# A change to a kernel

A Trainium2 kernel in raw Bass. Each change is traced through the code before it is run; then its result is given, and at the end why.

## The inputs

From the reference program:

~~~python
D_MODEL = 1024
BATCH = 1
SEQ = 512
DEPTH = 2
DEC_BATCH = 8
DEC_SEQ = 1
PAST_LEN = 1024
PAGE_SIZE = 128
N_MIXERS = 2
N_SWA_LAYERS = (DEPTH + 1) // 2
N_SSM_LAYERS = DEPTH // 2
HEAD_DIM = 64
N_HEADS = D_MODEL // HEAD_DIM
N_KV_HEADS = 4
GQA_GROUP = N_HEADS // N_KV_HEADS
WINDOW = 128
ATTN_BLOCK = WINDOW
CACHE_WIN = min(WINDOW, PAST_LEN)
PROMPT_WIN = min(WINDOW, SEQ)
SSM_GROUP = 16
N_SSM_GROUPS = D_MODEL // SSM_GROUP
SSM_STATE = 64
D_FF = 2816
CONV_W = 3
RMS_EPS = 1e-6
DT_MIN = 1e-3
DT_MAX = 1e-1
kernel_name = "swa_sink_s5_convffn_hybrid_step"
F32 = jnp.float32
~~~

The reference program's inputs, by name, type and shape:

~~~text
x_prompt: float32 [1, 512, 1024]
x_sample: float32 [8, 1, 1024]
cache_k: float32 [1, 8, 128, 4, 64]
cache_v: float32 [1, 8, 128, 4, 64]
state_ssm_re: float32 [1, 8, 64, 64]
state_ssm_im: float32 [1, 8, 64, 64]
state_conv: float32 [2, 8, 2, 5632]
norm_mix: float32 [2, 1024]
norm_ffn: float32 [2, 1024]
w_qkv: float32 [1, 1024, 1536]
w_o: float32 [1, 1024, 1024]
q_norm: float32 [1, 64]
k_norm: float32 [1, 64]
sinks: float32 [1, 16]
ssm_a_re: float32 [1, 64, 64]
ssm_a_im: float32 [1, 64, 64]
ssm_log_dt: float32 [1, 64]
ssm_b_re: float32 [1, 64, 64, 16]
ssm_b_im: float32 [1, 64, 64, 16]
ssm_c_re: float32 [1, 64, 16, 64]
ssm_c_im: float32 [1, 64, 16, 64]
ssm_d: float32 [1, 1024]
w_glu: float32 [1, 1024, 2048]
w_up: float32 [2, 1024, 5632]
conv_w: float32 [2, 3, 5632]
conv_b: float32 [2, 5632]
w_down: float32 [2, 2816, 1024]
~~~

## The kernel

This version passes the check below. Parts that the changes do not touch are left out, as marked.

~~~python
import math
from contextlib import ExitStack
import concourse.bass as bass
from concourse import mybir
ALU = mybir.AluOpType
ACT = mybir.ActivationFunctionType
AX = mybir.AxisListType
F32 = mybir.dt.float32
F32R = mybir.dt.float32r
BF16 = mybir.dt.bfloat16
P = 128
D, SEQ, NS = 1024, 512, 8
TOK = SEQ + NS
HALF = TOK // 2
KT = D // P
FF, F2 = 2816, 5632
NPAIR = FF // P // 2
HEADS, HD, KVH = 16, 64, 4
# ... lines 19 to 32 left out
for _l in range(2):
    if _l:
        STAGES.append(("glu", "wglu", 0, 16, KT))
    for _h in range(2):
        STAGES.append((f"up{_l}{_h}", "wup", (_l * 2 + _h) * 2 * NPAIR, 2 * NPAIR, KT))
        STAGES.append((f"dn{_l}{_h}", "wdn", (_l * 2 + _h) * KT, KT, NPAIR))
BASE, _u = {}, 0
for _s in STAGES:
    BASE[_s[0]] = _u
# ... lines 42 to 54 left out
def trunk_program(nc, i, o):
    with ExitStack() as ctx:
# ... lines 57 to 70 left out
        w_raw, w_hi, w_lo, w_end = [], [], [], []
        for b in range(2):
            for group, name, dt in ((w_raw, "w_raw", F32), (w_hi, "w_hi", F32R), (w_lo, "w_lo", F32R)):
                t, off = place(f"{name}{b}", NPAIR * P, dt)
# ... lines 75 to 78 left out
        hid_hi, D0 = place("hid_hi", NPAIR * TOK, F32R)
        hid_lo, _ = place("hid_lo", NPAIR * TOK, F32R)
# ... lines 81 to 183 left out
        KQ = NPAIR // 2
        MW, XW2 = KQ * P, KQ * HALF
# ... lines 186 to 193 left out
        ws_hi = [place(f"ws_hi{n}", MW, F32R, at=W_AT + 4 * MW * n)[0] for n in range(3)]
        ws_lo = [place(f"ws_lo{n}", MW, F32R, at=W_AT + 4 * MW * (3 + n))[0] for n in range(3)]
        t_sum = [place(f"t_sum{n}", HALF, at=(W_AT + 24 * MW, W_AT + 24 * MW + 1056, SQ0 + 8 * MW)[n])[0]
                 for n in range(3)]
        w_sum = [place(f"w_sum{n}", MW, at=SQ0 + 4 * MW * n)[0] for n in range(2)]
        assert W_AT + 24 * MW + 2112 <= nc.sbuf_usable_end and SQ0 + 8 * MW + 1040 <= SQS + 4 * TOK
# ... lines 200 to 227 left out
        hi_done, lo_done = sem("w_hi_done"), sem("w_lo_done")
# ... lines 229 to 250 left out
        def pair_base(g):
            return BASE[f"dn1{g // 4}"] + 2 * (g % 4)
# ... lines 253 to 290 left out
        def _(sp):
            def load_tile(stage, n, b):
                name, w, row, _, kt = INFO[stage]
                u = BASE[stage] + 2 * n + b
                sp.wait_ge(lo_done, u + 1)
# ... lines 296 to 300 left out
                sp.dma_start(w_raw[b][:, 0:kt * P], src).then_inc(w_in[b], 16)
# ... lines 302 to 361 left out
            sp.wait_ge(units_done, BASE["dn01"] + 2)
# ... lines 363 to 384 left out
            sp.wait_ge(units_done, BASE["glu"] + 2)
# ... lines 386 to 391 left out
            for h in range(2):
# ... lines 393 to 398 left out
                if h == 0:
# ... lines 400 to 404 left out
                    g = slice(CH * (KT - 1), CH * KT)
# ... lines 406 to 427 left out
            for s in ("up10", "dn10", "up11", "dn11"):
                load_stage(s)
            conv_out(1)
            for m in range(KT - 1):
                sp.wait_ge(evac, BASE["dn11"] + m + 3)
# ... lines 433 to 436 left out
            sp.wait_ge(evac, BASE["dn11"] + KT + 2)
# ... lines 438 to 440 left out
        def _(pool):
# ... lines 442 to 483 left out
            def cmul(o_re, o_im, a_re, a_im, b_re, b_im, conj=False, temps=None):
# ... lines 485 to 492 left out
                after(tt(o_re, t0, t1, ALU.add if conj else ALU.subtract))
                tt(t0, a_im, b_re, ALU.mult)
                after(tt(t1, a_re, b_im, ALU.mult))
                after(tt(o_im, t0, t1, ALU.subtract if conj else ALU.add))
# ... lines 497 to 510 left out
            def grow(t, lev, dst, src, n, j, conj=False):
                r4 = t[:].rearrange("p (q r n) -> p q r n", q=JQ, r=2)
                o, a = slice(dst * GC, (dst + n) * GC), slice(src * GC, (src + n) * GC)
# ... lines 514 to 531 left out
            def pad_queries(p):
                pool.wait_ge(evac, 2 + (8, 12)[p])
                for e in range(2):
                    r = slice(64 * e, 64 * e + 64)
# ... lines 536 to 571 left out
            def double_angles(lev, c):
                n = 1 << lev
                m = min(GP, P // n)
                q = slice(c * m, (c + 1) * m)
# ... lines 576 to 592 left out
                    grow(t, lev, dst, src, n, j, True)
                pool.dma_start(c_scr[j], t[:]).then_inc(sem(f"c_out{j % 2}"), 16)
                for lev, first, last in E_CHUNKS[j]:
                    for c in range(first, last):
                        double_angles(lev, c)
            for b in range(2):
                pool.wait_ge(sem(f"c_out{b}"), 16 * NJ // 2)
            for ri in range(2):
                pool.dma_start(e_scr.rearrange("j p (r n) -> r p j n", r=2)[ri],
                               e_all[:, ri * GP * NC:(ri + 1) * GP * NC].rearrange("p (j n) -> p j n", j=NJ)
                               ).then_inc(sem("e_out"), 16)
            def block_diagonals(j):
                d = ccd_view(j)
                c4 = cc[:].rearrange("p (r q c) -> p q r c", r=2, q=GP)
                for e in range(2):
                    r = slice(64 * e, 64 * e + 64)
                    after(pool.tensor_copy(d[r, :, :, e, :], c4[r, JQ * j:JQ * (j + 1)]))
                pool.sem_inc(sem("ccd_done"), 1)
            for h in range(2):
                after(pool.memset(ccd[h][:], 0.0))
            for j in range(NJ):
                block_diagonals(j)
            pool.wait_ge(sem("e_out"), 32)
            after(pool.memset(sel_w, 0.0))
            pool.memset(sel_w[:, 112:112 + GC], 1.0 / D).then_inc(sem("sel_made"), 1)
            pool.wait_ge(hid_ready, 2 * NPAIR)
            pool.wait_ge(crow_done, 44)
            u3 = u_in[:].rearrange("p (g c) -> p g c", g=GROUPS)
            pool.memset(u3[:, :, 0:NS], 0.0)
            pool.memset(u3[:, :, NS + NC:UW], 0.0).then_inc(sem("u_zeroed"), 1)
            def u_tile(k):
                pool.wait_ge(sem(f"h_out{k % 2}"), 16 * (k // 2 + 1))
                for s in range(SPG, CH):
                    gather(pool, k, s).then_inc(sem(f"u_late{k}"), 16)
                g = slice(CH * k, CH * (k + 1))
                pool.dma_start(u3[0:GC, g, 0:NS], h3[:, g, SEQ:TOK]).then_inc(sem(f"u_late{k}"), 16)
                pool.dma_start(u3[P - GC:P, g, NS + NC:UW], h3[:, g, SEQ:TOK]).then_inc(sem(f"u_late{k}"), 16)
            for k in range(KT - 1):
                u_tile(k)
            pool.wait_ge(units_done, BASE["glu"] + 2)
            for h in range(2):
                pool.memset(toep[:, h * CH * 512:(h + 1) * CH * 512], 0.0).then_inc(sem("toep_zeroed"), 1)
            x4 = xst[:].rearrange("p (q r c) -> p q r c", q=GP, r=2)
            for b in range(2):
                pool.wait_ge(sem(f"h_out{b}"), 8 * KT)
            pool.wait_ge(sem("rstd_u_done"), 1)
            pool.memset(x4[:, :, :, NS:NS + 1], 0.0)
            h4 = h0[:].rearrange("p (r q n) -> p r q n", r=2, q=GP)
            for ri in range(2):
                ins = pool.tensor_copy(x4[:, :, ri, 0:NS], h4[:, ri])
            ins.then_inc(sem("x_seeded"), 1)
            f3 = x_fin[:].rearrange("p (q r) -> p q r", r=2)
            for j in range(NJ):
                z = zst[j % 2][:].rearrange("p (r q c) -> p r q c", r=2, q=JQ)
                e = [t[:].rearrange("p (q c) -> p q c", q=JQ) for t in rots[j % ROTS]]
                t0 = ptmp[:, 0:JQ * 64].rearrange("p (q c) -> p q c", q=JQ)
                t1 = ptmp[:, JQ * 64:JQ * 128].rearrange("p (q c) -> p q c", q=JQ)
                out = x4[:, JQ * j:JQ * (j + 1), :, NS + 1:NS + 1 + NC]
                pool.wait_ge(sem("z_done"), j + 1)
                tt = pool.tensor_tensor
                tt(t0, z[:, 0], e[0], ALU.mult)
                after(tt(t1, z[:, 1], e[1], ALU.mult))
                after(tt(out[:, :, 0, :], t0, t1, ALU.subtract))
                tt(t0, z[:, 1], e[0], ALU.mult)
                after(tt(t1, z[:, 0], e[1], ALU.mult))
                tt(out[:, :, 1, :], t0, t1, ALU.add).then_inc(sem("x_done"), 1)
                pool.wait_ge(sem("x_done"), j + 1)
                pool.tensor_copy(f3[:, JQ * j:JQ * (j + 1)].rearrange("p q (r o) -> p q r o", o=1),
# ... lines 661 to 666 stand in the diff
                act.wait_ge(w_in[b], 8 * (u - b) + 16)
                act.wait_ge(units_done, u + 1)
                act.activation(w_hi[b][:, 0:kt * P], w_raw[b][:, 0:kt * P], ACT.Copy).then_inc(hi_done, 1)
            def norm_in(n, k, b, slots=2):
                if not (n == 0 and isinstance(k, int) and k < 2):
                    act.wait_ge(sqs_done, n * KT + k + 1 - slots)
                last = n == 2 and isinstance(k, int) and k == KT - 1
                if n != 2 or last:
                    act.activation(sq[b][:], tiles(x, k), ACT.Square).then_inc(sq_done, 1)
                if n in HX_NORM:
                    act.activation(tiles(hx_hi, k), tiles(x, k), ACT.Copy,
                                   scale=gains[:, bass.ds(n * KT + k, 1)]).then_inc(hx_hi_done, 1)
                if n == 2:
                    act.wait_ge(sem("e_out"), 32)
                    g = gains[:, bass.ds(n * KT + k, 1)]
                    act.activation(hg[:, bass.ds(k * TOK, SEQ)].rearrange("p (s c) -> p s c", s=CH),
                                   by_step(x[:, bass.ds(k * TOK, SEQ)]), ACT.Copy, scale=g)
                    act.activation(hg[:, bass.ds(k * TOK + SEQ, NS)], x[:, bass.ds(k * TOK + SEQ, NS)],
                                   ACT.Copy, scale=g).then_inc(sem("h_done"), 1)
                    if not last:
                        act.activation(sq[b][:], tiles(x, k), ACT.Square).then_inc(sq_done, 1)
            def norm_sd(n):
                act.wait_ge(stat_done, n + 1)
                if n == 2:
                    act.activation(rstd2, ps[:, 0, 0:UW], ACT.Sqrt, bias=eps[:]).then_inc(sd_done, 1)
                else:
                    act.activation(halves(sq[0][:]), stat_at(n), ACT.Sqrt, bias=eps[:]).then_inc(sd_done, 1)
            def stage(name, work, begin=0):
                n = INFO[name][3] // 2
                kt = INFO[name][4]
                nxt = ORDER.index(name) + 1
                k_next = STAGES[nxt][4] if nxt < len(STAGES) else None
                def body(it, k):
                    for b in range(2):
                        u = BASE[name] + 2 * it + b
                        waits_norm = name in NORM_OF and isinstance(it, int) and it == 0 and b == 0
                        if waits_norm and name != "qkv":
                            act.activation(first_out[:, 1 + int(name[2]):2 + int(name[2])], eps[:], ACT.Sqrt)
                        if k and name not in ("dn01", "glu"):
                            split(u + 2, b, k)
                        if waits_norm:
                            norm_sd(NORM_OF[name])
                        if name == "glu":
                            work(it, b, u, k)
                        else:
                            work(it, b, u)
                        if k and name == "dn01":
                            split(u + 2, b, k)
                first = n - 1 if name in ("qkv", "dn01") else 1 if name[:2] == "up" else 0
                for it in range(begin, first):
                    body(it, kt)
                if first < n - 1:
                    with act.Fori(first, n - 1) as it:
                        body(it, kt)
                body(n - 1, k_next)
            act.wait_ge(sem("eps_set"), 1)
            act.activation(first_out[:, 0:1], eps[:], ACT.Square)
            act.wait_ge(sem("gains_in"), 16)
            for k in range(KT):
                act.wait_ge(sem(f"x_in{k // 2 * 2}"), 16)
                act.activation(tiles(hx_hi, k), tiles(x, k), ACT.Copy,
                               scale=gains[:, k:k + 1]).then_inc(hx_hi_done, 1)
                if k in (1, 3):
                    split(k // 2, k // 2, KT)
            for k in range(KT):
                if k >= 2:
                    act.wait_ge(sqs_done, k - 1)
                act.activation(sq[k % 2][:], tiles(x, k), ACT.Square).then_inc(sq_done, 1)
# ... lines 735 to 829 left out
            NPR = HEADS // 2
            for j in range(NPR):
# ... lines 832 to 837 left out
                if j + 1 < NPR:
# ... lines 839 to 841 left out
                if j + 1 < NPR:
# ... lines 843 to 848 left out
            def a0_hi(g):
                u = pair_base(g)
                act.wait_ge(w_in[0], 8 * u + 16)
                act.wait_ge(units_done, u + 1)
                act.activation(w_hi[0][:, 0:2 * MW], w_raw[0][:, 0:2 * MW], ACT.Copy).then_inc(hi_done, 1)
            def l1_hi(g):
                act.wait_ge(sem("l_done"), 2 * g)
                act.activation(w_hi[0][:, 2 * MW:NPAIR * P], w_raw[0][:, 2 * MW:NPAIR * P],
                               ACT.Copy).then_inc(sem("s_hi"), 1)
            def a1_hi(g):
                u = pair_base(g) + 1
                act.wait_ge(w_in[1], 8 * (u - 1) + 16)
                act.wait_ge(units_done, u + 1)
                act.activation(w_hi[1][:, MW:NPAIR * P], w_raw[1][:, MW:NPAIR * P], ACT.Copy).then_inc(hi_done, 1)
            def s_hi(n, g):
                act.wait_ge(sem("s_sum"), 4 * g + n)
                if n == 1 and g % 4 == 0:
                    act.wait_ge(units_done, pair_base(g) + 2)
                if g:
                    act.wait_ge(sem("prod_done"), 5 * (g - 1) + PROD_AT[n])
                dst = w_hi[1][:, 0:MW] if n == 1 else ws_hi[n - 2][:]
                act.activation(dst, w_sum[0 if n in (1, 3) else 1][:], ACT.Copy).then_inc(sem("s_hi"), 1)
            def up_low_high(half, up):
                base = BASE[f"up1{half}"]
                def body(it, kind):
                    for b in range(2):
# ... lines 875 to 878 left out
                        if not (isinstance(it, int) and it == NPAIR - 1):
# ... lines 880 to 894 left out
                with act.Fori(KQ + 1, NPAIR - 1) as it:
                    body(it, "high")
                body(NPAIR - 1, "high")
            def ffn(layer, half):
                tb = 44 * layer
                hb = (2 * layer + half) * NPAIR
# ... lines 901 to 934 left out
                if layer == 1:
# ... lines 936 to 938 left out
                    hid_hi_of(NPAIR - 1)
                    for p in range(KT // 2):
# ... lines 941 to 950 left out
                        elif half == 0:
                            for b in range(2):
                                split(BASE["up11"] + b, b, KT)
                    return
                stage(f"up{layer}{half}", up)
                hid_hi_of(NPAIR - 1)
# ... lines 957 to 1019 left out
        def _(dve):
# ... lines 1021 to 1026 left out
            def split(u, b, kt):
                dve.wait_ge(hi_done, u + 1)
                dve.tensor_tensor(w_lo[b][:, 0:kt * P], w_raw[b][:, 0:kt * P],
                                  w_hi[b][:, 0:kt * P].bitcast(F32), ALU.subtract).then_inc(lo_done, 1)
            def norm_in(n, k, b, first=False):
# ... lines 1032 to 1037 left out
                if n in HX_NORM:
                    dve.wait_ge(hx_hi_done, HX_NORM[n] * KT + k + 1)
                    dve.scalar_tensor_tensor(tiles(hx_lo, k), tiles(x, k), gains[:, bass.ds(n * KT + k, 1)],
                                             tiles(hx_hi, k).bitcast(F32), ALU.mult,
                                             ALU.subtract).then_inc(hx_ready, 1)
# ... lines 1043 to 1046 left out
            def stage(name, take, work=None, begin=0):
# ... lines 1048 to 1051 left out
                def body(it, k):
                    for b in range(2):
                        u = BASE[name] + 2 * it + b
# ... lines 1055 to 1079 left out
            dve.sem_inc(lo_done, 2)
            dve.sem_inc(evac, 2)
            dve.wait_ge(sem("gains_in"), 16)
            for k in range(KT):
                dve.wait_ge(sem(f"x_in{k // 2 * 2}"), 16)
                dve.wait_ge(hx_hi_done, k + 1)
                dve.scalar_tensor_tensor(tiles(hx_lo, k), tiles(x, k), gains[:, k:k + 1],
                                         tiles(hx_hi, k).bitcast(F32), ALU.mult,
                                         ALU.subtract).then_inc(hx_ready, 1)
# ... lines 1089 to 1109 left out
            def cmul(out, a_r, a_i, src, n, at=0):
# ... lines 1111 to 1115 left out
                after(tt(o4[:, 0], t4[:, 0], t4[:, 1], ALU.subtract))
# ... lines 1117 to 1119 left out
            def angles():
# ... lines 1121 to 1127 left out
                after(ts(prm[:, 7 * GP:9 * GP], prm[:, 5 * GP:7 * GP], MAGIC, None, ALU.subtract))
# ... lines 1129 to 1135 left out
            def powers(levels):
# ... lines 1137 to 1142 left out
                for lev in levels:
# ... lines 1144 to 1147 left out
                    after(tt(pv[:, lev, 0], m, m2, ALU.subtract))
            def factor():
# ... lines 1150 to 1162 left out
                after(tt(pk[13], pk[14], pk[15], ALU.subtract))
# ... lines 1164 to 1261 left out
            def attn_out(j, part):
# ... lines 1263 to 1271 left out
                else:
                    dve.wait_ge(sem("o_hi"), j + 1)
                    tt(tiles(op_lo, j)[:, 0:SEQ], o, tiles(op_hi, j)[:, 0:SEQ].bitcast(F32),
                       ALU.subtract).then_inc(op_ready, 1)
# ... lines 1276 to 1280 left out
                if j < WIDE_DVE:
                    dve.wait_ge(sem("recip"), j + 1)
                    if j:
                        dve.wait_ge(sem("r_turned"), j)
                    wide, r = wide_of(j)
                    dve.tensor_copy(wide, r).then_inc(sem("r_wide"), 1)
            def sample_max():
                dve.wait_ge(sem("s_st_done"), 1)
                dve.wait_ge(sem("s_rstd"), 1)
                after(dve.tensor_reduce(s_soft[:, 0:1], s_st[:], AX.X, ALU.max))
                ts(s_soft[:, 1:2], s_soft[:, 0:1], s_soft[:, 7:8], nsink_row[:], ALU.mult,
                   ALU.min).then_inc(sem("s_maxed"), 1)
            def sample_norm():
                dve.wait_ge(sem("s_exp"), 1)
                after(tt(s_soft[:, 4:5], s_soft[:, 2:3], s_soft[:, 3:4], ALU.add))
                after(dve.reciprocal(s_soft[:, 5:6], s_soft[:, 4:5]))
                ts(s_pr[:], s_pr[:], s_soft[:, 5:6], None, ALU.mult).then_inc(sem("s_pr_done"), 1)
            def sample_out():
                dve.wait_ge(sem("pT_even"), 5)
                sc = s_st[:].rearrange("p (n k e g) -> p e k g n", n=NS, k=2, e=2)
                hi, lo = [t[:].rearrange("p (k g t) -> p k g t", k=2, g=4)[:, :, :, SEQ:TOK] for t in (op_hi, op_lo)]
                for e in range(2):
                    r = slice(64 * e, 64 * e + 64)
                    ins = dve.tensor_copy(hi[r], sc[r, e])
                after(ins)
                for e in range(2):
                    r = slice(64 * e, 64 * e + 64)
                    ins = tt(lo[r], sc[r, e], hi[r].bitcast(F32), ALU.subtract)
                ins.then_inc(sem("s_ready"), 1)
            NPR = HEADS // 2
            for j in range(NPR):
                weights(j)
                if j == 0:
                    sample_copy()
                if j >= 1:
                    attn_out(j - 1, 0)
                if j + 2 < NPR:
                    masked(j + 2, 0)
                if j == 0:
                    query_copy(2)
                if j == 1:
                    sample_norm()
                if j >= 1:
                    attn_out(j - 1, 1)
                if j + 2 < NPR:
                    masked(j + 2, 1)
                if j == 0:
                    sample_max()
                if j == 5:
                    sample_out()
            for part in range(2):
                attn_out(NPR - 1, part)
            def residual(name, n=None):
                def take(it, b, u):
                    m = 2 * it + b
                    dve.wait_ge(units_done, u + 3)
                    tt(halves(tiles(x, m)), acc(b), halves(tiles(x, m)), ALU.add).then_inc(evac, 1)
                def work(it, b, u):
                    if n is not None:
                        dve.wait_ge(evac, u + 3)
                        norm_in(n, 2 * it + b, b, isinstance(it, int) and it == 0 and b == 0)
                stage(name, take, work)
            def a0_lo(g):
                dve.wait_ge(hi_done, pair_base(g) + 1)
                for c in (slice(0, MW), slice(MW, 2 * MW)):
                    tt(w_lo[0][:, c], w_raw[0][:, c], w_hi[0][:, c].bitcast(F32), ALU.subtract).then_inc(sem("w0_lo"), 1)
            def l1_lo(g):
# ... lines 1348 to 1357 stand in the diff
                tt(lo, w_sum[0 if n in (1, 3) else 1][:], hi.bitcast(F32), ALU.subtract).then_inc(sem("s_lo"), 1)
            def s_sums(g):
                dve.wait_ge(w_in[1], 8 * pair_base(g) + 16)
                tt(w_sum[0][:], w_raw[1][:, 0:MW], w_raw[1][:, MW:2 * MW], ALU.add).then_inc(sem("s_sum"), 1)
                dve.wait_ge(sem("s_sum"), 4 * g + 1)
                tt(w_sum[1][:], w_sum[0][:], w_raw[0][:, 0:MW], ALU.subtract).then_inc(sem("s_sum"), 1)
            def s_sum3(g):
                dve.wait_ge(sem("s_lo"), 4 * g + SUM_AT[1])
                tt(w_sum[0][:], w_raw[0][:, 0:MW], w_raw[1][:, 0:MW], ALU.subtract).then_inc(sem("s_sum"), 1)
            def s_sum4(g):
                dve.wait_ge(sem("s_lo"), 4 * g + SUM_AT[2])
# ... lines 1369 to 1374 stand in the diff
                return x[:, c0:c0 + HALF]
            def add_to(g, bank, tile, h):
                v = x_part(g, tile, h)
                return tt(v, ps[:, 4 * (g % 2) + bank, 0:HALF], v, ALU.add)
            def take_u(g, n):
                dve.wait_ge(sem("prod_done"), 5 * g + PROD_AT[("p1", 2, 3)[n]])
                if n == 2:
                    dve.wait_ge(sem("taken"), 4 * g + 3)
                add_to(g, 0, *((0, 0), (0, 1), (1, 1))[n]).then_inc(sem("taken"), 1)
            def take_p5(g):
                dve.wait_ge(sem("prod_done"), 5 * g + PROD_AT[1])
                add_to(g, 2, 1, 1).then_inc(sem("taken"), 1)
            def take_rest(g, part):
                if part == 0:
                    dve.wait_ge(sem("l_done"), 2 * g + 1)
                    dve.wait_ge(sem("taken"), 4 * g + 4)
                    add_to(g, 1, 0, 0)
                    add_to(g, 2, 0, 1).then_inc(evac, 1)
                else:
                    dve.wait_ge(sem("l_done"), 2 * g + 2)
                    ins = add_to(g, 3, 1, 1)
                    if g == 7:
                        ins.then_inc(sem("y_half"), 1)
                    dve.wait_ge(units_done, pair_base(g) + 4)
                    add_to(g, 0, 1, 0).then_inc(evac, 1)
            def down_pairs(half):
                for p in range(KT // 2):
                    g = first_pair(half) + p
                    if p:
                        s_lo(1, g)
                        s_sum3(g)
                        l1_lo(g)
# ... lines 1407 to 1413 stand in the diff
                    if p < KT // 2 - 1:
# ... lines 1415 to 1420 stand in the diff
                    if p < KT // 2 - 1:
                        s_lo(2, g + 1)
                        take_u(g + 1, 0)
                    if p == 0:
                        take_rest(g, 0)
                    take_rest(g, 1)
                if half == 0:
                    split(BASE["up11"] + 1, 1, KT)
            def up_low_high(half, take, work):
                base = BASE[f"up1{half}"]
                g = first_pair(half)
                def body(it, prev, kind):
                    for b in range(2):
                        u = base + 2 * it + b
                        first = half == 0 and isinstance(it, int) and it == 0 and b == 0
                        last = isinstance(it, int) and it == NPAIR - 1
                        if first:
                            split(u + 2, b, KT)
                            norm_rstd(3)
                        if last and b == 1:
                            s_sums(g)
                            take_u(g, 0)
                            s_lo(2, g)
                        take(it, b, u)
                        if last and b == 0:
                            a0_lo(g)
                        elif last:
                            s_lo(1, g)
                            s_sum3(g)
                            l1_lo(g)
# ... lines 1451 to 1457 stand in the diff
                        elif not first:
                            split(u + 2, b, KT)
                        work(it, b, u, prev, kind)
                body(0, None, "low")
                with dve.Fori(1, KQ) as it:
                    body(it, "low", "low")
                body(KQ, "low", "high")
                with dve.Fori(KQ + 1, NPAIR - 1) as it:
                    body(it, "high", "high")
                body(NPAIR - 1, "high", None)
            def ffn(layer, half):
                hb = (2 * layer + half) * NPAIR
                if half == 0:
                    dve.wait_ge(sem("pre_done"), layer + 1)
                    if layer == 0:
                        dve.wait_ge(sem("attn_stored"), 1)
                    for b in range(2):
                        ins = dve.memset(up_row[b][:, 0:2], 0.0)
                    after(ins)
                def hid_lo_of(it, kind=None):
                    dve.wait_ge(hid_hi_done, hb + it + 1)
                    dve.wait_ge(hid_prod, hb + it + 1)
                    if kind == "low":
                        for h, t in enumerate((park_b, park_t)):
                            c = bass.ds(it * TOK + h * HALF, HALF)
                            ins = tt(hid_lo[:, c], t[:, bass.ds(it * HALF, HALF)], hid_hi[:, c].bitcast(F32),
                                     ALU.subtract)
                    else:
                        ins = tt(tiles(hid_lo, it), hid[:], tiles(hid_hi, it).bitcast(F32), ALU.subtract)
                    if kind == "high":
                        for n in range(3):
                            c = bass.ds((it - KQ) * HALF, HALF)
                            ins = tt(th_lo[n][:, c], t_sum[n][:], th_hi[n][:, c].bitcast(F32), ALU.subtract)
                    ins.then_inc(hid_ready, 1)
                def product(it, c, kind):
                    done = 2 * (2 * KQ) * half + 2 * it
                    step = sem("t_step")
                    if kind is None:
                        tt(hid[:], silu_g[:], c[:], ALU.mult).then_inc(hid_prod, 1)
                    elif kind == "low":
                        pb, pt = [t[:, bass.ds(it * HALF, HALF)] for t in (park_b, park_t)]
                        tt(pb, silu_g[:, 0:HALF], c[:, 0:HALF], ALU.mult).then_inc(step, 1)
                        tt(hid[:, HALF:TOK], silu_g[:, HALF:TOK], c[:, HALF:TOK], ALU.mult).then_inc(step, 1)
                        dve.wait_ge(step, done + 2)
                        tt(pt, hid[:, HALF:TOK], pb, ALU.subtract).then_inc(hid_prod, 1)
                    else:
                        pb, pt = [t[:, bass.ds((it - KQ) * HALF, HALF)] for t in (park_b, park_t)]
                        tt(hid[:], silu_g[:], c[:], ALU.mult).then_inc(step, 1)
                        dve.wait_ge(step, done + 1)
                        tt(t_sum[0][:], hid[:, HALF:TOK], pt, ALU.subtract).then_inc(step, 1)
                        dve.wait_ge(step, done + 2)
                        tt(t_sum[1][:], t_sum[0][:], pb, ALU.subtract)
                        tt(t_sum[2][:], hid[:, 0:HALF], t_sum[0][:], ALU.subtract).then_inc(hid_prod, 1)
                def take(it, b, u):
                    n = 2 * (hb + it) + b
                    dve.wait_ge(units_done, u + 3)
                    if not (hb == 0 and isinstance(it, int) and it == 0):
                        dve.wait_ge(conv_first, n - 1)
                        dve.wait_ge(conv_done, n - 1)
                    tt(halves(up_row[b][:, 2:UCOL]), acc(b), halves(rstd[:]), ALU.mult).then_inc(evac, 1)
                def work(it, b, u, prev=None, kind=None):
                    t = 2 * it + b + 22 * half
                    n = 2 * (hb + it) + b
                    dve.wait_ge(evac, u + 3)
                    dve.wait_ge(conv_first, n + 1)
                    c = conv[b]
                    stt(c[:, 0:SEQ], up_row[b][:, 0:SEQ], cw[:, bass.ds(t * 3, 1)], c[:, 0:SEQ],
                        ALU.mult, ALU.add).then_inc(conv_part, 1)
# ... lines 1526 to 1538 left out
                if layer == 1:
                    up_low_high(half, take, work)
                    hid_lo_of(NPAIR - 1)
# ... lines 1542 to 1544 left out
                hid_lo_of(NPAIR - 1)
                if (layer, half) == (0, 1):
                    dve.wait_ge(late_in, 32)
                    dve.wait_ge(sem("ccd_done"), NJ)
                    for h in range(2):
                        g = slice(h * GROUPS // 2, (h + 1) * GROUPS // 2)
# ... lines 1551 to 1581 left out
            def z_part(j):
# ... lines 1583 to 1586 left out
                tt(z_lo[:, c0:c0 + SEQ].rearrange(in_steps, b=2, s=CH // 2), turned,
                   z_hi[:, c0:c0 + SEQ].bitcast(F32).rearrange(in_steps, b=2, s=CH // 2), ALU.subtract)
                tt(z_lo[:, c0 + SEQ:c0 + TOK], ps[:, 6, 0:NS],
                   z_hi[:, c0 + SEQ:c0 + TOK].bitcast(F32), ALU.subtract).then_inc(op_ready, 1)
            a4 = ah0[:].rearrange("p (r q n) -> p r q n", r=2, q=GP)
            for j in range(NJ):
# ... lines 1593 to 1605 left out
                after(tt(vr[1], vt[1], v0, ALU.subtract))
# ... lines 1607 to 1647 left out
        def _(pe):
            def unit(stage, n, b, hi, lo, kwait=None):
                unit_part(stage, n, b, hi, lo, 0, INFO[stage][4], kwait)
            def unit_part(stage, n, b, hi, lo, k0, k1, kwait=None):
                kt = INFO[stage][4]
                u = BASE[stage] + 2 * n + b
                early = isinstance(u, int) and u in (2, 3)
                at = acc_of(u) if early else acc(b)
                if k0 == 0:
                    pe.wait_ge(lo_done, u + 3)
                    if not early:
                        pe.wait_ge(evac, u + 1)
                for k in range(k0, k1):
                    if kwait:
                        pe.wait_ge(kwait[0], kwait[1] + k + 1)
                    wh, wl = w_hi[b][:, k * P:(k + 1) * P], w_lo[b][:, k * P:(k + 1) * P]
# ... lines 1664 to 1692 left out
            def down_pairs(half):
                h0_of = lambda k0, h: [(t, lambda k: (k0 + k) * TOK + h * HALF) for t in (hid_hi, hid_lo)]
                t_of = lambda n: [(t, lambda k: k * HALF) for t in (th_hi[n], th_lo[n])]
                w_of = lambda b, c0: [t[b][:, c0:c0 + MW] for t in (w_hi, w_lo)]
                ws_of = lambda n: [t[n - 2][:] for t in (ws_hi, ws_lo)]
                def multiply(out, w, xs, n, start, stop):
                    (xh, at), (xl, _) = xs
                    for k in range(n):
                        wh, wl = [t[:, k * P:(k + 1) * P] for t in w]
                        c = slice(at(k), at(k) + HALF)
# ... lines 1703 to 1707 left out
                def leftover(g, bank, first):
                    l1, l2 = [[t[b][:, 2 * MW:NPAIR * P] for t in (w_hi, w_lo)] for b in range(2)]
                    if first:
                        pe.wait_ge(hid_ready, hb + NPAIR)
# ... lines 1712 to 1717 left out
                hb = (2 + half) * NPAIR
                for p in range(KT // 2):
                    g = first_pair(half) + p
                    u = pair_base(g)
# ... lines 1722 to 1736 left out
                    multiply(bank[1], w_of(0, MW), h0_of(KQ, 0), KQ, True, True).then_inc(units_done, 1)
# ... lines 1738 to 1750 left out
                    pe.wait_ge(lo_done, u + 1 + 3)
# ... lines 1752 to 1754 left out
                    multiply(bank[0], w_of(1, MW), t_of(2), KQ, False, True)
# ... lines 1756 to 1796 left out
            def scores(j, half):
                p, g, _ = a_split(2 * j)
                if j == 0 and half == 0:
                    pe.wait_ge(sem("ksT_done"), 2)
                    pe.wait_ge(sem("kp_done"), 2)
                elif j == 0:
                    pe.wait_ge(sem("first_taken"), 1)
                elif j == 1 and half == 0:
                    pe.wait_ge(sem("maxed"), 1)
                elif j == 1 or (j == 2 and half == 0):
                    pe.wait_ge(evac, 2 + 12)
                elif half == 0:
                    pe.wait_ge(sem("first_taken"), j)
                else:
                    pe.wait_ge(sem("maxed"), j)
                for blk in (2 * half, 2 * half + 1):
                    k0 = max(blk - 1, 0)
                    w = (blk - k0 + 1) * P
                    c1 = (blk % 2) * 256 + 256
                    for e in range(2):
                        r = slice(64 * e, 64 * e + 64)
                        ins = pe.matmul(ps[:, score_bank(j, half, e), c1 - w:c1],
                                        qkvT[r, (4 * p + g) * TOK + blk * P:(4 * p + g) * TOK + (blk + 1) * P],
                                        kp[p][r, k0 * P:k0 * P + w], start=True, stop=True)
                ins.then_inc(sem(f"scored{half}"), 1)
            def qt(t, c0, n, e=None):
                rows = slice(0, P) if e is None else slice(64 * e, 64 * e + 64)
# ... lines 1824 to 1871 left out
            for u in range(2, 12):
# ... lines 1873 to 1889 left out
                if 8 <= u < 11:
                    scores((u - 8) // 2, u % 2)
# ... lines 1892 to 1899 left out
                for n in (n0, n0 + 1):
                    for p in range(2):
                        for e in range(2):
                            c0, v0 = n * HEADS + 8 * p + 4 * e, n * 256 + (2 * p + e) * HD
                            pe.matmul(ps[64 * e:64 * e + 64, 5, 384 + c0:384 + c0 + 4], vc[:, v0:v0 + HD],
                                      s_pT[:, c0:c0 + 4], start=True, stop=True)
            def turn(a):
                pe.wait_ge(sem("exp_done"), a + 1)
                if a == 0:
                    pe.wait_ge(sem("first_taken"), 2)
                elif a % 2 and a < 12:
                    pe.wait_ge(sem("pT_even"), a // 2 + 1)
                elif a % 2 == 0 and a < 14:
                    pe.wait_ge(sem("pT_odd"), a // 2)
                elif a == 14:
                    pe.wait_ge(sem("pT_even"), 7)
                elif a == 13:
                    pe.wait_ge(sem("maxed"), NPR)
                else:
                    pe.wait_ge(sem("pT_odd"), 7)
                if a == 4:
                    sample_turn()
                if a in (5, 6, 7, 8):
                    sample_values(2 * (a - 5))
                b = head_bank(a)
                for blk in range(NB):
                    for prev in ((0,) if blk == 0 else (1, 0)):
                        slot = 2 * blk - prev
                        c0 = blk * 256 + (0 if prev else P)
                        ins = pe.transpose(ps[:, b + slot // 4, (slot % 4) * P:(slot % 4) * P + P],
                                           probs_of(a)[:, c0:c0 + P], ident[:])
                ins.then_inc(sem("p_turned"), 1)
            def reciprocals(j):
                pe.wait_ge(sem("r_wide"), j + 1)
                if j == 0:
                    pe.wait_ge(sem("q_copied"), 4)
                else:
                    pe.wait_ge(sem("r_out"), j)
                for blk in range(NB):
                    ins = pe.transpose(ps[:, 7, blk * P:(blk + 1) * P], r_wide[:, blk * P:(blk + 1) * P], ident[:])
                ins.then_inc(sem("r_turned"), 1)
            def pv(j):
                p, g, _ = a_split(2 * j)
                pe.wait_ge(sem("pT_even"), j + 1)
                pe.wait_ge(sem("pT_odd"), j + 1)
                if j:
                    pe.wait_ge(sem("o_done"), j)
                for blk in range(NB):
                    for prev in ((0,) if blk == 0 else (1, 0)):
                        slot = 2 * blk - prev
                        for e in range(2):
                            v0 = (blk - prev) * 256 + (2 * p + e) * HD
                            ins = pe.matmul(ps[64 * e:64 * e + 64, 6, blk * P:(blk + 1) * P],
                                            vtok[:, v0:v0 + HD], probsT[e][:, slot * P:(slot + 1) * P],
                                            start=(prev == 1 or blk == 0), stop=(prev == 0))
                ins.then_inc(sem("pv_done"), 1)
            NPR = HEADS // 2
            turn(0)
            scores(1, 1)
            scores(2, 0)
            sample_scores()
            sample_stat()
            stats(2)
            for j in range(NPR):
                if j:
                    turn(2 * j)
                if j and j + 2 < NPR:
                    scores(j + 2, 0)
# ... lines 1968 to 1981 stand in the diff
            stage("dn00", hid_hi, hid_lo, (hid_ready, 0))
            stage("up01", hx_hi, hx_lo, None)
            stage("dn01", hid_hi, hid_lo, (hid_ready, NPAIR))
            def tables(j):
                return wst[:, j * 1024:(j + 1) * 1024].rearrange("p (q r n) -> p q r n", q=JQ, r=2)
            def turn_tables(j):
                g4 = tables(j)
                if j == 1:
                    pe.wait_ge(evac, BASE["glu"] + 2)
                if j >= 2:
                    pe.wait_ge(sem("wst_out"), j - 1)
                for q in range(JQ):
                    for ri in range(2):
                        m = 2 * q + ri
                        ins = pe.transpose(ps[:, turn_bank(j) + m // 4, (m % 4) * P:(m % 4) * P + P],
                                           g4[:, q, ri, :], ident[:])
                ins.then_inc(sem("g_turned"), 1)
            def responses(j):
                g4 = tables(j)
                if j == 0:
                    pe.wait_ge(sem("g_in"), 16 * NJ)
                pe.wait_ge(sem("ccd_done"), j + 1)
                for ri in range(2):
                    for q in range(JQ):
                        ins = pe.matmul(ps[32 * q:32 * q + 32, 6 + j // 4, (j % 4) * P:(j % 4) * P + P],
                                        ccd_view(j)[:, q, ri].rearrange("p e c -> p (e c)"), g4[:, q, ri, :],
                                        start=(ri == 0), stop=(ri == 1), skip_group_check=True)
                ins.then_inc(sem("resp_done"), 1)
            def turn_responses(h):
                pe.wait_ge(sem("resp_out"), h + 1)
                for m in range(4):
                    ins = pe.transpose(ps[:, 6 + h, m * P:(m + 1) * P], resp_t[:, m * P:(m + 1) * P], ident[:])
                ins.then_inc(sem("resp_turned"), 1)
            def states_in(j):
                pe.wait_ge(sem("u_ready"), j + 1)
                pe.wait_ge(sem("wst_out"), NJ if j == 2 else j + 1)
                if j >= 1:
                    pe.wait_ge(sem("v_used"), 1 if j == 1 else j - 1)
                for q in range(JQ):
                    gp = JQ * j + q
                    for ri in range(2):
                        for e in range(2):
                            g = 2 * gp + e
                            c0 = (gp * 2 + ri) * P + 64 * e
                            ins = pe.matmul(ps[64 * e:64 * e + 64, v_bank(j) + ri, q * 72:(q + 1) * 72],
                                            wst[:, c0:c0 + 64], u_in[:, g * UW + NS:(g + 1) * UW],
                                            start=True, stop=True)
                ins.then_inc(sem("v_done"), 1)
            def y_out(q, e):
                return ps[0:YW, 4 + e, q * P:(q + 1) * P]
            def table_outputs(j):
                if j == 0:
                    pe.wait_ge(sem("wst_out"), NJ - 1)
                    pe.wait_ge(sem("toep_in0"), 16 * CH)
                if j == NJ // 2:
                    pe.wait_ge(sem("toep_in1"), 16 * CH)
                if j >= 1:
                    pe.wait_ge(sem("yc_done"), j)
                t3 = toep[:].rearrange("p (h t g c) -> p h t g c", h=2, t=CH, c=GC)
                for q in range(JQ):
                    for e in range(2):
                        g = 2 * (JQ * j + q) + e
                        pe.matmul(y_out(q, e), u_in[:, g * UW:g * UW + YW], t3[:, g // 32, :, g % 32, :],
                                  start=(q == 0), stop=False, skip_group_check=True)
            def state_outputs(j):
                c5 = recs[j % 2][:].rearrange("p (q r n) -> p q r n", q=JQ, r=2)
                pe.wait_ge(sem(f"c_in{j % 2}"), 16 * (j // 2 + 1))
                pe.wait_ge(sem("x_done"), j + 1)
                if j == 0:
                    pe.wait_ge(sem("x_seeded"), 1)
                for q in range(JQ):
                    for ri in range(2):
                        c0 = ((JQ * j + q) * 2 + ri) * XW
                        for e in range(2):
                            r = slice(64 * e, 64 * e + 64)
# ... lines 2057 to 2105 left out
            stage("up11", hx_hi, hx_lo, None)
            down_pairs(1)
def kernel(**inputs):
# ... lines 2109 to 2122 left out
    d["wup"] = a["w_up"].reshape(2, KT, P, 2, 2 * NPAIR, P).transpose(0, 4, 3, 2, 1, 5).reshape(-1, P, KT * P)
    d["wdn"] = a["w_down"].reshape(2, 2, NPAIR, P, KT, P).transpose(0, 1, 4, 3, 2, 5).reshape(-1, P, NPAIR * P)
# ... lines 2125 to 2180 left out
~~~

## The check

Each version is built for the chip and then run in the instruction-level simulator with its race detector on. The run must end, and the outputs must be finite and agree with the reference within bounds. A version can fail by a data race, a semaphore race, a deadlock, NaN or inf, wrong values, a read of memory that it has not written, or a refusal by the build. The simulator fills memory that was never written with NaN and refuses most reads of bytes that still belong to an earlier tile.

## Change 1, to the kernel above

~~~diff
--- before.py
+++ after.py
@@ -661,6 +661,12 @@
                                  x4[:, JQ * j:JQ * (j + 1), :, XW - 1:XW]).then_inc(sem("x_fin_done"), 1)
             pool.wait_ge(sem("conv_next_in"), 48)
             pre_rows()
+            for g in range(KT):
+                pool.wait_ge(hi_done, pair_base(g) + 2)
+                pool.wait_ge(lo_done, pair_base(g) + 3)
+                c = slice(MW, NPAIR * P)
+                pool.tensor_tensor(w_lo[1][:, c], w_raw[1][:, c], w_hi[1][:, c].bitcast(F32),
+                                   ALU.subtract).then_inc(lo_done, 1)
         @block.scalar
         def _(act):
             def split(u, b, kt):
@@ -1348,10 +1354,6 @@
                 dve.wait_ge(sem("s_hi"), 5 * g + HI_AT["l1"])
                 c = slice(2 * MW, NPAIR * P)
                 tt(w_lo[0][:, c], w_raw[0][:, c], w_hi[0][:, c].bitcast(F32), ALU.subtract).then_inc(sem("w0_lo"), 1)
-            def a1_lo(g):
-                dve.wait_ge(hi_done, pair_base(g) + 2)
-                c = slice(MW, NPAIR * P)
-                tt(w_lo[1][:, c], w_raw[1][:, c], w_hi[1][:, c].bitcast(F32), ALU.subtract).then_inc(lo_done, 1)
             def s_lo(n, g):
                 dve.wait_ge(sem("s_hi"), 5 * g + HI_AT[n])
                 hi, lo = (w_hi[1][:, 0:MW], w_lo[1][:, 0:MW]) if n == 1 else (ws_hi[n - 2][:], ws_lo[n - 2][:])
@@ -1369,6 +1371,7 @@
                 tt(w_sum[1][:], w_raw[0][:, MW:2 * MW], w_sum[1][:], ALU.subtract).then_inc(sem("s_sum"), 1)
                 dve.wait_ge(sem("s_sum"), 4 * g + 4)
                 dve.wait_ge(sem("w0_lo"), 3 * g + 3)
+                dve.wait_ge(lo_done, pair_base(g) + 2)
                 dve.sem_inc(lo_done, 1)
             def x_part(g, tile, h):
                 c0 = (2 * (g % 4) + tile) * TOK + h * HALF
@@ -1407,7 +1410,6 @@
                         s_sum4(g)
                         s_lo(3, g)
                         take_u(g, 1)
-                        a1_lo(g)
                         take_p5(g)
                         s_lo(4, g)
                         take_u(g, 2)
@@ -1415,6 +1417,7 @@
                         a0_lo(g + 1)
                         s_sums(g + 1)
                     elif half == 0:
+                        dve.wait_ge(lo_done, BASE["up11"] + 2)
                         split(BASE["up11"], 0, KT)
                     if p:
                         take_rest(g, 0)
@@ -1451,7 +1454,6 @@
                             s_sum4(g)
                             s_lo(3, g)
                             take_u(g, 1)
-                            a1_lo(g)
                             take_p5(g)
                             s_lo(4, g)
                             take_u(g, 2)
@@ -1968,14 +1970,14 @@
                 turn(2 * j + 1)
                 if j == 0:
                     turn_stats(2)
+                reciprocals(j)
+                if j + 2 < NPR:
+                    scores(j + 2, 1)
                 if j == NPR - 2:
                     pe.wait_ge(sem("s_ready"), 1)
                     unit_part("wo", 0, 0, op_hi, op_lo, 0, 3, (op_ready, 0))
                 elif j == NPR - 1:
                     unit_part("wo", 0, 0, op_hi, op_lo, 3, 6, (op_ready, 0))
-                reciprocals(j)
-                if j + 2 < NPR:
-                    scores(j + 2, 1)
                 pv(j)
             two_units("wo", op_hi, op_lo, 6, (op_ready, 0), 3)
             stage("up00", hx_hi, hx_lo, (hx_ready, KT))
~~~

### Trace

1. The hunks, in order.
- Pool, end of its program: a loop `for g in range(KT)` waits `hi_done >= pair_base(g) + 2` and `lo_done >= pair_base(g) + 3`, then writes `w_lo[1][:, MW:NPAIR*P]` and increments `lo_done`.
- DVE: `a1_lo` is removed, with its wait on `hi_done`.
- DVE `s_sum4`: a wait `lo_done >= pair_base(g) + 2` before `dve.sem_inc(lo_done, 1)`.
- DVE `down_pairs`: the `a1_lo(g)` call goes; `lo_done >= BASE["up11"] + 2` is added before `split(BASE["up11"], 0, KT)`.
- DVE `up_low_high`: the `a1_lo(g)` call goes.
- PE: `reciprocals(j)` and `scores(j + 2, 1)` move ahead of the "wo" `unit_part`.

2. Counting `lo_done`. `dve.sem_inc(lo_done, 2)` seeds 2, and `split(u)` raises it to u + 3. With B = pair_base(g), all units below B done means B + 2. The old order in a pair was `s_sum4` (B + 3), then `a1_lo` (B + 4). PE waits `lo_done, u + 1 + 3`, which is B + 4, before `w_of(1, MW)`. The new order is `s_sum4` on DVE to B + 3, Pool's wait for B + 3, then Pool's increment to B + 4. The same total results.

3. Can two increments mix? For g = 1, `s_sum4(1)` waits B(1) + 2 = B(0) + 4, which is Pool's increment for g = 0. So DVE's increment follows Pool's. For g = 0, the previous increments are DVE splits of the up10 stage; the new wait B + 2 covers their completion. For g = 4, the units before dn11 are the up11 splits, ordered on DVE. After g = 3, BASE["up11"] = B(3) + 2, so `lo_done >= BASE["up11"] + 2` is B(3) + 4, Pool's last for that half. `split(BASE["up11"])` then raises it to B(3) + 5. Pool's g = 4 wait is pair_base(4) + 3, reached only by `s_sum4(4)`. Every increment is separated from its neighbour of the other engine by a wait.

4. Does that added wait in `down_pairs` deadlock? Pool at g = 3 needs `hi_done >= B + 2`, from ACT `a1_hi(3)`, and `lo_done >= B + 3`, from `s_sum4(3)`, which is earlier on DVE. ACT's `a1_hi` waits on `w_in[1]` and `units_done >= u + 1` with u = B + 1, thus B + 2. Previously DVE's own `a1_lo` waited on the same `hi_done` at an earlier point, so no new upstream need arises. `take_p5(g)`, `s_lo(4, g)` and `take_u(g, 2)` now precede the wait. Their PE products could need B + 4, which Pool supplies without DVE's further help.

5. Does Pool arrive at all? Its last earlier work is `pre_rows()` after `conv_next_in`, following the layer-1 state loop. These precede the up10 stage by program dependency; `pre_done` for layer 1 is waited by DVE's `ffn`. Pool then has nothing more, so the loop is reached.

6. Buffers of Pool's op. It reads `w_raw[1]` columns MW.. and `w_hi[1]` columns MW... `w_raw[1]` reload is `sp.wait_ge(lo_done, u + 1)` in `load_tile`; for the next b = 1 tile u = B + 3, so B + 4, after Pool's increment. `w_raw[1]` being loaded is covered by `hi_done`, since `a1_hi` waited on `w_in[1]`. Could `hi_done >= B + 2` be met by other increments? `a0_hi` and `a1_hi` are both ACT, in order, so B + 2 means `a1_hi` done.

7. WAR on `w_lo[1]`. PE must have finished the preceding use of columns MW.. before Pool writes. `a1_hi` waits `units_done >= B + 2`, meaning units through B - 1 done, and the leftover `l2` columns of the previous pair are read by PE before its last `units_done`. Chain through `hi_done` orders it. Later overwriters of `w_hi[1]`: next `a1_hi` waits `units_done`, which follows PE, which follows Pool. The split of up11 unit 1 on ACT is `split(BASE["up11"] + b, b, KT)`; it writes `w_hi[1]` after `w_raw[1]` is reloaded, thus after Pool.

8. Other readers: `s_sums(g + 1)` and `s_sum3` only read `w_raw[1]`; `s_lo(1, g)` writes `w_lo[1][:, 0:MW]`, disjoint. KQ = 5 or 11 // 2: FF // P = 22, NPAIR = 11, KQ = 5, MW = 640; the slice is 640:1408. The names `hi_done`, `pair_base` and `MW` are outer.

9. Legality: Pool with SBUF operands, F32R output and F32 bitcast input, the same form as on DVE. Pool performs `tensor_tensor` subtract elsewhere in `cmul`. Consecutive Pool instructions share no bytes.

10. PE move. At j = 6, `reciprocals(6)` waits `r_wide >= 7` and `r_out >= 6`. Does either need "wo"? DVE `attn_out` and `masked` do not wait on `units_done` here. `sample_out` at j == 5 gives `s_ready` from `pT_even >= 5`, already past. `scores(j + 2, 1)` is absent for j = 6, 7. The "wo" parts write `acc(0)`, while reciprocals use bank 7; `evac` and bank assignments for `acc` are left out. For j < 6 the order is unchanged, as neither branch fires.

11. Does the moved part disturb banks against `turn(14)` or `pv`? Part 0..3 still comes before `pv(6)`, and part 3..6 before `pv(7)`; relative order to `turn` stands.

12. Forecast: the riskiest access is Pool's `w_lo[1]` write; `lo_done >= pair_base(g) + 3` and PE's `u + 1 + 3` close it, with DVE's new waits ordering the mixed increments. No failure was found, so a pass is expected.

Verdict before the run: it passes the check (chance of passing: 80 in 100).

### Result

The version passed the check. It also gave the right result on a Trainium2 chip.

## Why change 1 passed

A near version failed with a semaphore race:

~~~text
SemaphoreRace: DVE (I-5399) increments semaphore 103:w_lo_done from 128 to 129 and is not ordered after SP (I-10803)'s wait for it >= 128, which can be met by Pool (I-1903) (incremented it to 128) and also by this update: on hardware the wait may pass after either.
~~~

From that version to this one:

~~~diff
--- before.py
+++ after.py
@@ -1372,4 +1372,5 @@
                 dve.wait_ge(sem("s_sum"), 4 * g + 4)
                 dve.wait_ge(sem("w0_lo"), 3 * g + 3)
+                dve.wait_ge(lo_done, pair_base(g) + 2)
                 dve.sem_inc(lo_done, 1)
             def x_part(g, tile, h):
@@ -1417,4 +1418,5 @@
                         s_sums(g + 1)
                     elif half == 0:
+                        dve.wait_ge(lo_done, BASE["up11"] + 2)
                         split(BASE["up11"], 0, KT)
                     if p:
~~~

The delicate point is the shared count `lo_done`, which Pool now raises between DVE increments; the near version's run shows what goes wrong. With `NPAIR` = 11 the stage sizes put `BASE["up11"]` at 126 and `pair_base(3)` at 124. The last Pool increment of that half therefore takes the count from 127 to 128, and DVE's `split(BASE["up11"], 0, KT)` takes it from 128 to 129. SP's `load_tile` waits `lo_done, u + 1`, which is 128 for u = 127, and that wait guards the reload of `w_raw[1]` that Pool still reads.

Without `dve.wait_ge(lo_done, BASE["up11"] + 2)` nothing orders DVE's increment after Pool's or after SP's wait, so either could meet that wait. That is the message's pair: the values 128 and 129 fit this split, though the ids are not mapped to lines in print. With the wait, DVE cannot increment until Pool has, and only Pool's update can satisfy 128.

The `s_sum4` wait, `pair_base(g) + 2`, does the same inside a half: for g = 1 it equals `pair_base(0) + 4`, Pool's previous result. A version lacking only that one was not run. The rule, that a wait must not be met by an unordered second increment, comes from the message. Before the change DVE issued both increments itself, in order.

The trace in hindsight. Step 3 decided it: it showed every increment of `lo_done` separated from the other engine's by a wait, including `B(3) + 4` = 128 before the `up11` split. Step 6 found the matching SP wait on the `w_raw[1]` reload. Step 9 has false words. It says "Consecutive Pool instructions share no bytes", but all eight trips write the same `w_lo[1][:, MW:NPAIR * P]`; the wait for `pair_base(g) + 3` keeps them apart, since the previous trip ends at `pair_base(g) + 2` within a half. Step 7 on the `l2` reads before `units_done`, step 5 on `pre_rows`, and step 10 on the bank of `acc(0)` rest on left-out lines. The pass settles those for the simulated program.

To carry over. When one of several increments of a shared counting semaphore moves to another engine, list every increment in value order and check at each change of engine that the next increment is ordered after the preceding one, as by a wait on the preceding value, or else after every wait that the preceding value meets, also where the next stage's first increment follows the loop.
